# A change to a kernel

A Trainium2 kernel in Tile. Each change is traced through the code before it is run; then its result is given, and at the end why.

## The inputs

From the reference program:

~~~python
D_MODEL = 1024
BATCH = 1
SEQ = 512
DEPTH = 2
N_EVEN = (DEPTH + 1) // 2
N_ODD = DEPTH // 2
HG_HEADS = 4
HG_DK = 128
HG_DV = 128
HG_WIDTH = HG_HEADS * HG_DK
HG_CHUNK = 32
CV_CH = D_MODEL - HG_HEADS * HG_DV
CV_K = 31
IN_COLS = 4 * HG_WIDTH + 2 * CV_CH
POOL_WINDOWS = (2, 4, 8, 16)
POOL_GROUPS = len(POOL_WINDOWS)
POOL_CH = D_MODEL // POOL_GROUPS
MEM_LEN = 256
XA_HEADS = 4
XA_DH = D_MODEL // XA_HEADS
D_FF = -(-(8 * D_MODEL) // (3 * 256)) * 256
ALPHA = (2 * DEPTH) ** 0.25
BETA = (8 * DEPTH) ** -0.25
LN_EPS = 1e-5
RMS_EPS = 1e-6
N_A_LAYERS = DEPTH // 2
N_B_LAYERS = DEPTH - N_A_LAYERS
GLA_HEADS = 4
GLA_KEY_DIM = D_MODEL // 2
GLA_VAL_DIM = D_MODEL
GLA_HK = GLA_KEY_DIM // GLA_HEADS
GLA_HV = GLA_VAL_DIM // GLA_HEADS
GLA_GATE_RANK = 16
GLA_GATE_NORM = 16.0
GLA_CHUNK = 64
A_PROJ = 2 * GLA_KEY_DIM + 2 * GLA_VAL_DIM + GLA_GATE_RANK
SWA_HEAD_DIM = 64
SWA_Q_HEADS = D_MODEL // SWA_HEAD_DIM
SWA_GROUP = 8
SWA_KV_HEADS = SWA_Q_HEADS // SWA_GROUP
def setup_inputs(seed=0):
    out = dict(first_inputs(seed))
    for name, value in second_inputs(seed + 1).items():
        if name != "x":
            out[name + "_2"] = value
    return out
def setup_inputs(seed=0):
    import zlib
    import numpy as np
    out = dict(_drawn_inputs(seed))
    spreads = {}
    factors = {'lb_param': 4.502,
     'mem_ln_g': 8.0,
     'mem_ln_b': 3.469,
     'hg_norm_g': 8.0,
     'cv_b': 5.804,
     'cv_ln_g': 8.0,
     'cv_ln_b': 8.0,
     'pool_scale': 6.3,
     'a_onorm_2': 4.872,
     'kv_norm_2': 8.0,
     'b_sinks_2': 35.172,
     'ln_mlp_2': 3.784,
     'ln_final_2': 7.449}
    for name, (base, spread) in spreads.items():
        noise = np.random.default_rng([zlib.crc32(name.encode()), seed]).standard_normal(out[name].shape)
        drawn = base * np.exp(spread * noise) if base else spread * noise
        out[name] = __import__('jax').numpy.asarray(drawn.astype(out[name].dtype))
    for name, factor in factors.items():
        out[name] = (out[name] * factor).astype(out[name].dtype)
    return out
~~~

## The kernel

This version passes the check below.

~~~python
from contextlib import ExitStack, contextmanager
import numpy as np
import concourse.bass as bass
import concourse.bacc as bacc
import concourse.tile as tile
from concourse import mybir
from concourse.bass_utils import run_bass_kernel_spmd
F32 = mybir.dt.float32
F32R = mybir.dt.float32r
I32 = mybir.dt.int32
AF = mybir.ActivationFunctionType
ALU = mybir.AluOpType
AX = mybir.AxisListType
ALPHA = 4.0 ** 0.25
LN_EPS = 1e-5
RMS_EPS = 1e-6
HG_SCALE_KEYS = 128
D_FF = 2816
IDENT = 0
TRI = 128
REV = 256
DEC = 384
NCONST = 416
TRI_B = 416
REV_B = 544
NSHAPE = 672
HALVES = ((0, 1), (2, 3))
BIAS_W = 384
def shape_constants():
    c = np.zeros((128, NSHAPE), np.float32)
    i = np.arange(128)
    c[:, IDENT:IDENT + 128] = np.eye(128)
    for size, tri, rev in ((32, TRI, REV), (64, TRI_B, REV_B)):
        same = (i[:, None] // size) == (i[None, :] // size)
        c[:, tri:tri + 128] = same & (i[:, None] <= i[None, :])
        c[:, rev:rev + 128] = same & (i[:, None] > i[None, :])
    return c
def pool_bands():
    i, j = np.arange(128)[:, None], np.arange(128)[None, :]
    c = np.zeros((128, 4, 160), np.float32)
    for g, w in enumerate((2, 4, 8, 16)):
        band = (j >= i) & (j - i < w)
        c[:, g, :128] = band / w - (i == j)
        c[:, g, 128:144] = (band / np.minimum(j + 1, w) - (i == j))[:, :16]
        c[:, g, 144:160] = ((j + 128 - i < w) / w)[:, :16]
    return c
def bucket_onehot():
    m = np.arange(BIAS_W)
    dist = 255 - m
    n = np.maximum(dist, 0)
    large = 16 + (np.log(np.maximum(n, 1) / 16) / np.log(128 / 16) * 16).astype(np.int32)
    bucket = np.where(n < 16, n, np.minimum(large, 31)).astype(np.int32)
    valid = (dist >= 0) & (dist < 128)
    c = np.zeros((33, BIAS_W), np.float32)
    c[bucket[valid], m[valid]] = 1.0
    c[32, ~valid] = 1.0
    return c
class Net:
    def __init__(self, tc, a, ctx):
        self.tc, self.nc, self.a = tc, tc.nc, a
        pool = lambda name, bufs, **kw: ctx.enter_context(tc.tile_pool(name=name, bufs=bufs, **kw))
        self.const = pool("const", 1)
        self.wp = pool("wp", 4)
        self.rawp = pool("rawp", 7)
        self.big = pool("big", 14)
        self.work = pool("work", 2)
        self.small = pool("small", 4)
        self.mm = pool("mm", 5, space=bass.MemoryType.PSUM)
        self.aux = pool("aux", 3, space=bass.MemoryType.PSUM)
        self.n = 0
        nc = self.nc
        self.consts = self.const.tile([128, NCONST], F32, name="consts")
        nc.sync.dma_start(self.consts[:, :DEC], a["consts"][:, :DEC])
        self.ident = self.consts[:, IDENT:IDENT + 128]
        self.gains_T = self.const.tile([128, 40], F32, name="gains_T")
        self.half = self.const.tile([128, 8], F32, name="half")
        nc.gpsimd.memset(self.half, -0.5)
        self.r = []
        for t in range(4):
            self.r.append(self.const.tile([128, 1024], F32, name=f"r{t}"))
            nc.sync.dma_start(self.r[t], a["x"][0, t * 128:(t + 1) * 128, :])
            if t == 1:
                self.first = self.chunk(a["ab_w_in"][0], 2560, ahead=0)
    @contextmanager
    def later(self, by):
        p = self.tc.cur_priority
        self.tc.cur_priority = p + by
        yield
        self.tc.cur_priority = p
    def nm(self, s):
        self.n += 1
        return f"{s}_{self.n}"
    def slot(self, shape, dt=F32, name="s"):
        return self.big.tile(shape, dt, tag="big", name=self.nm(name))
    def wt(self, shape, tag, dt=F32, bufs=2):
        return self.work.tile(shape, dt, tag=tag, name=self.nm(tag), bufs=bufs)
    def st(self, shape, tag):
        if len(shape) == 3:
            return self.small.tile(shape, F32, tag="bn", name=self.nm(tag), bufs=4)
        t = self.small.tile([128, 8], F32, tag="st", name=self.nm(tag), bufs=16)
        return t[:, :shape[1]]
    def bank(self, shape):
        return self.mm.tile(shape, F32, tag="mm", name=self.nm("mm"))
    def xbank(self, shape):
        return self.aux.tile(shape, F32, tag="aux", name=self.nm("aux"))
    def bload(self, dst, ap):
        self.nc.sync.dma_start(dst, ap.unsqueeze(0).broadcast_to(list(dst.shape)))
    def bcast(self, ap, tag, width):
        t = self.work.tile([128, width], F32, tag=tag, name=self.nm(tag), bufs=2)
        self.bload(t, ap)
        return t
    def bslot(self, ap):
        t = self.slot([128, 1024], name="gain")
        self.bload(t, ap)
        return t
    def tmp(self):
        return self.wt([128, 512], "tmp", bufs=3)
    def split(self, hi, lo, src):
        self.nc.scalar.activation(hi, src, AF.Copy)
        self.nc.vector.tensor_tensor(lo, src, hi.bitcast(F32), ALU.subtract)
    def chunk(self, W, c0, w=512, k0=0, nk=8, ahead=150, gain=None, big=False):
        nc = self.nc
        units = []
        with self.tc.high_priority(offset=ahead):
            for k in range(k0, k0 + nk, 2):
                raw = self.rawp.tile([128, 2, w], F32, tag="raw", name=self.nm("raw"))
                nc.sync.dma_start(
                    raw, W[k * 128:(k + 2) * 128, c0:c0 + w].rearrange("(k p) c -> p k c", p=128))
                if big:
                    u = self.slot([128, 2, 2, w], F32R, "wb")
                else:
                    u = self.wp.tile([128, 2, 2, w], F32R, tag="w", name=self.nm("w"))
                if gain is None:
                    self.split(u[:, 0], u[:, 1], raw)
                else:
                    for i in range(2):
                        g = gain[:, k + i:k + i + 1]
                        nc.scalar.activation(u[:, 0, i], raw[:, i], AF.Identity, scale=g)
                        nc.vector.scalar_tensor_tensor(u[:, 1, i], raw[:, i], g, u[:, 0, i].bitcast(F32),
                                                       ALU.mult, ALU.subtract)
                units.append(u)
        return units
    def mm3(self, ps, lh, ll, rh, rl, start, stop):
        nc = self.nc
        nc.tensor.matmul(ps, lh, rh, start=start, stop=False)
        nc.tensor.matmul(ps, lh, rl, start=False, stop=False)
        nc.tensor.matmul(ps, ll, rh, start=False, stop=stop)
    def lin_a(self, xT, W, c0, evac, w=512, halves=False, width=512, **kw):
        units = kw.pop("units", None) or self.chunk(W, c0, w, **kw)
        nf = w // 128
        spans = [(0, width // 2), (width // 2, width)] if halves else [(0, width)]
        for t0, t1 in spans:
            ps = [self.bank([128, t1 - t0]) for _ in range(nf)]
            for k in range(8):
                u = units[k // 2]
                xh, xl = xT(k)
                for f in range(nf):
                    sl = slice(f * 128, f * 128 + 128)
                    self.mm3(ps[f], u[:, 0, k % 2, sl], u[:, 1, k % 2, sl],
                             xh[:, t0:t1], xl[:, t0:t1], k == 0, k == 7)
            for f in range(nf):
                evac(f, ps[f], t0, t1)
    def lin_out(self, xT, W, first, norm, nxt, k0=0, nk=8, between=None):
        split = 4 if between else 0
        ua = self.chunk(W, 0, 512, k0, nk)
        ps = [None] * 4
        if between:
            for t in range(4):
                ps[t] = self.bank([128, 512])
                self.mm_b(ps[t:t + 1], [t], xT, ua, range(split), nk)
            between()
        ub = self.chunk(W, 512, 512, k0, nk, big=True)
        ev = self.tail(512, first, norm, nxt())
        for half, t in ((0, 0), (1, 0), (0, 1), (1, 1), (0, 2), (0, 3), (1, 2), (1, 3)):
            if half == 0:
                p = ps[t] or self.bank([128, 512])
                self.mm_b([p], [t], xT, ua, range(split, nk), nk)
                self.resid(t, p, 0, first)
            else:
                p = self.bank([128, 512])
                self.mm_b([p], [t], xT, ub, range(nk), nk)
                ev(t, p)
    def mm_b(self, ps, tiles, xT, units, ks, nk):
        for k in ks:
            u = units[k // 2]
            xh, xl = xT(k)
            for i, t in enumerate(tiles):
                tk = slice(t * 128, t * 128 + 128)
                self.mm3(ps[i], xh[:, tk], xl[:, tk], u[:, 0, k % 2], u[:, 1, k % 2], k == 0, k == nk - 1)
    def lin_b(self, xT, W, c0, evac, w=512, k0=0, nk=8, groups=((0, 1, 2, 3),), **kw):
        units = self.chunk(W, c0, w, k0, nk, **kw)
        for tiles in groups:
            ps = [self.bank([128, w]) for _ in tiles]
            self.mm_b(ps, tiles, xT, units, range(nk), nk)
            for i, t in enumerate(tiles):
                evac(t, ps[i])
    def pair_view(self, hi, lo):
        return lambda k: (hi[k // 4][:, k % 4, :], lo[k // 4][:, k % 4, :])
    def new_xT(self, name="xT", n=2):
        hi = [self.slot([128, 4, 512], F32R, name + "h") for _ in range(n)]
        lo = [self.slot([128, 4, 512], F32R, name + "l") for _ in range(n)]
        return hi, lo
    def transpose4(self, src):
        ps = self.xbank([128, 4, 128])
        for j in range(4):
            self.nc.tensor.transpose(ps[:, j, :], src[:, j * 128:j * 128 + 128], self.ident)
        return ps
    def to_T(self, src, hi, lo, t, half):
        ps = self.transpose4(src)
        tk = slice(t * 128, t * 128 + 128)
        self.split(hi[half][:, :, tk], lo[half][:, :, tk], ps)
    def rstd(self, var, out, eps, scale=None):
        nc = self.nc
        n = out.shape[-1]
        if scale is None:
            nc.gpsimd.tensor_scalar(out, var, eps, None, ALU.add)
        else:
            nc.gpsimd.tensor_scalar(out, var, scale, eps, ALU.mult, ALU.add)
        nc.gpsimd.tensor_tensor(out, out, self.half[:, :n], ALU.pow)
    def ln_stats(self, parts, eps=LN_EPS):
        nc = self.nc
        st = self.st([128, len(parts), 6], "bn")
        for i, p in enumerate(parts):
            nc.vector.bn_stats(st[:, i, :], p)
        mv = self.st([128, 2], "mv")
        nc.vector.bn_aggr(mv, st)
        rs = self.st([128, 1], "rs")
        self.rstd(mv[:, 1:2], rs, eps)
        return mv, rs
    def ln_tile(self, x, g, b, dst=None):
        nc = self.nc
        dst = x if dst is None else dst
        mv, rs = self.ln_stats([x[:, :512], x[:, 512:]])
        nc.vector.scalar_tensor_tensor(dst, x, mv[:, 0:1], g, ALU.subtract, ALU.mult)
        nc.vector.scalar_tensor_tensor(dst, dst, rs[:, 0:1], b, ALU.mult, ALU.add)
    def resid(self, t, ps, c0, first=False):
        r = self.r[t][:, c0:c0 + 512]
        if first:
            self.nc.vector.scalar_tensor_tensor(r, r, ALPHA, ps, ALU.mult, ALU.add)
        else:
            self.nc.vector.tensor_tensor(r, r, ps, ALU.add)
    def hgrn_mixer(self):
        nc, a = self.nc, self.a
        W = a["ab_w_in"][0]
        hi, lo = self.new_xT()
        for t in range(4):
            for half in range(2):
                self.to_T(self.r[t][:, half * 512:half * 512 + 512], hi, lo, t, half)
        xT = self.pair_view(hi, lo)
        pack1 = self.slot([128, 4, 512], name="pack1")
        pack2 = self.slot([128, 4, 512], name="pack2")
        lb, om, hg, cg = (pack1[:, i, :] for i in range(4))
        cb = pack2[:, 2, :]
        cw, cwT = pack2[:, 3, 0:128], pack2[:, 3, 128:256]
        nc.gpsimd.dma_start(cw[0:124, :], a["cv_w"][0, :, 0, :].rearrange("j (c p) -> (j c) p", p=128))
        nc.gpsimd.dma_start(cw[124:128, :], a["cv_b"][0].rearrange("(c p) -> c p", p=128))
        cps = self.xbank([128, 128])
        nc.tensor.transpose(cps, cw, self.ident)
        nc.scalar.activation(cwT, cps, AF.Copy)
        u = self.slot([128, 4, 512], name="u")
        acc = self.slot([128, 4, 512], name="acc")
        def ev_gate(f, ps, t0, t1):
            nc.scalar.activation(u[:, f, t0:t1], ps, AF.Sigmoid)
        def ev_a(f, ps, t0, t1):
            nc.vector.tensor_tensor(u[:, f, t0:t1], u[:, f, t0:t1], ps, ALU.mult)
        self.lin_a(xT, W, 2560, ev_gate, halves=True, units=self.first)
        self.lin_a(xT, W, 2048, ev_a)
        mT = self.mem_T(0)
        lbr = self.slot([128, 3, 512], name="lbr")
        nc.gpsimd.dma_start(lbr, a["lb_param"].unsqueeze(0).broadcast_to([128, 3, 512]))
        nc.vector.tensor_tensor(om, lbr[:, 0], lbr[:, 1], ALU.max)
        nc.vector.tensor_tensor(om, om, lbr[:, 2], ALU.max)
        for i in range(3):
            nc.vector.tensor_tensor(lbr[:, i], lbr[:, i], om, ALU.subtract)
        nc.scalar.activation(lbr, lbr, AF.Exp)
        nc.vector.tensor_tensor(om, lbr[:, 0], lbr[:, 1], ALU.add)
        nc.vector.tensor_tensor(om, om, lbr[:, 2], ALU.add)
        nc.vector.reciprocal(om, om)
        nc.vector.tensor_tensor(lb, lbr[:, 0], om, ALU.mult)
        nc.vector.tensor_scalar(om, lb, -1.0, 1.0, ALU.mult, ALU.add)
        lf = self.slot([128, 4, 512], name="lf")
        kt = self.slot([128, 4, 512], name="kt")
        ke = self.slot([128, 4, 512], name="ke")
        def ev_f(t, ps):
            nc.scalar.activation(lf[:, t], ps, AF.Sigmoid)
            nc.scalar.activation(kt[:, t], ps, AF.Sigmoid, scale=-1.0)
            nc.vector.tensor_tensor(lf[:, t], lf[:, t], om, ALU.mult)
            nc.vector.tensor_tensor(lf[:, t], lf[:, t], lb, ALU.add)
            nc.vector.tensor_tensor(kt[:, t], kt[:, t], om, ALU.mult)
        self.lin_b(xT, W, 512, ev_f)
        v = self.slot([128, 4, 512], name="v")
        self.lin_b(xT, W, 1024, lambda t, ps: nc.scalar.activation(v[:, t], ps, AF.Copy))
        nc.scalar.activation(lf, lf, AF.Ln)
        with self.later(3000):
            self.conv(u, acc, cwT)
        qt = self.slot([128, 4, 512], name="qt")
        dec = pack2[:, 3, 256:320].rearrange("p (t h c) -> p t h c", t=4, h=4)
        for t in range(4):
            self.cums(t, lf[:, t], kt[:, t], ke[:, t], qt[:, t], dec[:, t], TRI, REV, 32)
        self.lin_b(xT, W, 0, lambda t, ps: nc.vector.tensor_tensor(qt[:, t], qt[:, t], ps, ALU.mult))
        self.kv_k(0, mT)
        self.kv_v(0, mT)
        g = self.slot([128, 4, 512], name="g")
        self.bload(hg, a["hg_norm_g"][0])
        def ev_g(t, ps):
            nc.scalar.activation(g[:, t], ps, AF.Silu)
            nc.gpsimd.tensor_tensor(g[:, t], g[:, t], hg, ALU.mult)
        self.masked = [pack2[:, i, :].rearrange("p (h t) -> p h t", h=4) for i in range(2)]
        nc.gpsimd.memset(pack2[:, 0:2, :], 0.0)
        col = lambda x: lambda t, h: x[:, t, h * 128:h * 128 + 128]
        self.recur(qt, kt, ke, col(v), dec, TRI, 32, 128, col(qt))
        self.lin_b(xT, W, 1536, ev_g, ahead=700)
        yh, yl = self.new_xT("yT")
        for t in range(4):
            nc.gpsimd.tensor_tensor(qt[:, t], qt[:, t], g[:, t], ALU.mult)
            self.to_T(qt[:, t, :], yh, yl, t, 0)
        self.bload(cg, a["cv_ln_g"][0])
        self.bload(cb, a["cv_ln_b"][0])
        def conv_norm():
            for t in range(4):
                ps = self.xbank([128, 4, 128])
                for f in range(4):
                    nc.tensor.transpose(ps[:, f, :], acc[:, f, t * 128:t * 128 + 128], self.ident)
                pf = ps.rearrange("p a b -> p (a b)")
                mv, rs = self.ln_stats([pf])
                cu = self.tmp()
                nc.vector.scalar_tensor_tensor(cu, pf, mv[:, 0:1], cg, ALU.subtract, ALU.mult)
                nc.vector.scalar_tensor_tensor(cu, cu, rs[:, 0:1], cb, ALU.mult, ALU.add)
                nc.scalar.activation(cu, cu, AF.Silu)
                self.to_T(cu, yh, yl, t, 1)
        lg, lb_ = self.gains("ln_mix", 0)
        yT = self.pair_view(yh, yl)
        Wo = a["ab_w_out"][0]
        self.lin_out(yT, Wo, True, (lg, lb_), self.next_split, between=conv_norm)
    def gains(self, name, l):
        return self.bcast(self.a[name + "_g"][l], "w4k", 1024), self.bcast(self.a[name + "_b"][l], "w4k", 1024)
    def tail(self, c0, first, norm, nxt):
        def ev(t, ps):
            self.resid(t, ps, c0, first)
            if norm is not None:
                self.ln_tile(self.r[t], *norm)
            nxt(t)
        return ev
    def next_split(self):
        hi, lo = self.hi, self.lo = self.new_xT()
        def nxt(t):
            for half in range(2):
                self.to_T(self.r[t][:, half * 512:half * 512 + 512], hi, lo, t, half)
        return nxt
    def next_pool(self):
        nc = self.nc
        hi, lo = self.pool = self.new_xT("pool")
        bands = self.slot([128, 4, 160], name="bands")
        nc.gpsimd.dma_start(bands, self.a["bands"])
        def nxt(t):
            for half in range(2):
                ps = self.xbank([128, 4, 128])
                for j in range(4):
                    g = 2 * half + j // 2
                    cols = slice(half * 512 + j * 128, half * 512 + j * 128 + 128)
                    if t == 0:
                        nc.tensor.matmul(ps[:, j, :16], self.r[0][:, cols], bands[:, g, 128:144], start=True, stop=True)
                        nc.tensor.matmul(ps[:, j, 16:], self.r[0][:, cols], bands[:, g, 16:128], start=True, stop=True)
                    else:
                        nc.tensor.matmul(ps[:, j, :], self.r[t][:, cols], bands[:, g, :128], start=True, stop=False)
                        nc.tensor.matmul(ps[:, j, :16], self.r[t - 1][:, cols], bands[:, g, 144:160],
                                         start=False, stop=True)
                tk = slice(t * 128, t * 128 + 128)
                self.split(hi[half][:, :, tk], lo[half][:, :, tk], ps)
        return nxt
    def rms_scale(self, t):
        ss = self.st([128, 1], "ss1")
        sq = self.zbuf()
        self.nc.scalar.activation(sq, self.r[t], AF.Square, accum_out=ss)
        rs = self.st([128, 1], "rs")
        self.rstd(ss, rs, RMS_EPS, 1.0 / 1024)
        return rs, sq
    def zbuf(self):
        return self.slot([128, 1024], name="z")
    def load_gains(self):
        nc, a = self.nc, self.a
        rows = self.tmp()[:40, :128]
        for i, g in enumerate((a["ln_mix_2"][0], a["ln_mix_2"][1], a["ln_mlp_2"][0], a["ln_mlp_2"][1], a["kv_norm_2"])):
            nc.gpsimd.dma_start(rows[8 * i:8 * i + 8, :], g.rearrange("(k p) -> k p", p=128))
        ps = self.xbank([128, 40])
        nc.tensor.transpose(ps, rows, self.ident[:40, :40])
        nc.scalar.activation(self.gains_T, ps, AF.Copy)
    def gain(self, i):
        return self.gains_T[:, 8 * i:8 * i + 8]
    def next_unit(self):
        hi, lo = self.hi, self.lo = self.new_xT()
        def nxt(t):
            rs, z = self.rms_scale(t)
            self.nc.scalar.activation(z, self.r[t], AF.Identity, scale=rs)
            for half in range(2):
                self.to_T(z[:, half * 512:half * 512 + 512], hi, lo, t, half)
        return nxt
    def next_out(self, g, out):
        def nxt(t):
            rs, z = self.rms_scale(t)
            self.nc.vector.scalar_tensor_tensor(z, self.r[t], rs, g, ALU.mult, ALU.mult)
            self.nc.sync.dma_start(out[0, t * 128:(t + 1) * 128, :], z)
        return nxt
    def conv(self, u, acc, cwT):
        nc = self.nc
        for lag in range(31):
            for f in range(4):
                col = cwT[:, 4 * (30 - lag) + f:4 * (30 - lag) + f + 1]
                bias = cwT[:, 124 + f:125 + f]
                src, dst = u[:, f, :512 - lag], acc[:, f, lag:]
                if lag == 0:
                    (nc.gpsimd if f == 3 else nc.vector).tensor_scalar(dst, src, col, bias, ALU.mult, ALU.add)
                elif f == 3:
                    p = self.wt([128, 512], "conv", bufs=1)[:, lag:]
                    nc.scalar.activation(p, src, AF.Identity, scale=col)
                    nc.gpsimd.tensor_tensor(dst, dst, p, ALU.add)
                else:
                    nc.vector.scalar_tensor_tensor(dst, src, col, dst, ALU.mult, ALU.add)
    def cums(self, t, lf, kt, ke, qt, dec, tri, rev, size, scale=1.0):
        nc = self.nc
        pb = self.xbank([128, 512])
        nc.tensor.matmul(pb, self.consts[:, tri:tri + 128], lf, start=True, stop=True)
        pr = self.xbank([128, 512])
        nc.tensor.matmul(pr, self.consts[:, rev:rev + 128], lf, start=True, stop=True)
        nc.scalar.activation(qt, pb, AF.Exp, scale=scale)
        nc.scalar.activation(ke, pr, AF.Exp, scale=scale)
        nc.vector.tensor_tensor(ke, ke, kt, ALU.mult)
        nc.scalar.activation(lf, pb, AF.Exp, scale=-scale)
        nc.vector.tensor_tensor(kt, kt, lf, ALU.mult)
        pd = self.transpose4(qt)
        nc.vector.tensor_copy(dec, pd[:, :, size - 1::size])
    def recur(self, qt, kt, ke, vh, dec, tri, size, dv, out):
        states = {}
        po = self.bank([128, 512 // dv, dv])
        def intra(t):
            states[t] = self.advance(t, qt, kt, ke, vh, dec, states.get(t - 1), tri, size, dv)
            return states[t]
        self.staged(range(4), intra, lambda t, got: self.readout(t, got, states.get(t - 1), vh, size, dv, out, po))
    def advance(self, t, qt, kt, ke, vh, dec, before, tri, size, dv):
        nc = self.nc
        nch = 128 // size
        ps = self.transpose4(qt[:, t, :])
        qT = self.tmp().rearrange("p (h t) -> p h t", h=4)
        nc.scalar.activation(qT, ps, AF.Copy)
        ps = self.transpose4(kt[:, t, :])
        kT = self.tmp().rearrange("p (h t) -> p h t", h=4)
        nc.scalar.activation(kT, ps, AF.Copy)
        sc = self.xbank([128, 4, 128])
        for h in range(4):
            nc.tensor.matmul(sc[:, h, :], kT[:, h, :], qT[:, h, :], start=True, stop=True)
        P = self.masked[t % 2]
        mask = self.consts[:, tri:tri + 128].bitcast(I32).unsqueeze(1).broadcast_to([128, 4, 128])
        nc.vector.copy_predicated(P, mask, sc)
        new = self.slot([128, nch, 4, dv], name="S")
        per = 512 // dv
        for c in range(nch):
            rows = slice(c * size, c * size + size)
            for h0 in range(0, 4, per):
                d = self.xbank([128, per, dv])
                for h in range(h0, h0 + per):
                    nc.tensor.matmul(d[:, h - h0, :], ke[rows, t, h * 128:h * 128 + 128], vh(t, h)[rows, :],
                                     start=True, stop=True)
                for h in range(h0, h0 + per):
                    p = new[:, c - 1, h, :] if c else None if before is None else before[0][:, nch - 1, h, :]
                    if p is None:
                        nc.vector.tensor_copy(new[:, c, h, :], d[:, h - h0, :])
                    else:
                        nc.vector.scalar_tensor_tensor(new[:, c, h, :], p, dec[:, t, h, c:c + 1], d[:, h - h0, :],
                                                       ALU.mult, ALU.add)
        return new, qT, P
    def readout(self, t, got, before, vh, size, dv, out, po):
        nc = self.nc
        nch = 128 // size
        per = 512 // dv
        new, qT, P = got
        if before is None:
            zero = self.wt([128, 256], "w4k", bufs=2)[:, :dv]
            nc.gpsimd.memset(zero, 0.0)
        for h0 in range(0, 4, per):
            for h in range(h0, h0 + per):
                o = po[:, h - h0, :]
                starts = [zero if before is None else before[0][:, nch - 1, h, :]]
                starts += [new[:, c, h, :] for c in range(nch - 1)]
                nc.tensor.matmul(o, P[:, h, :], vh(t, h), start=True, stop=False)
                for c in range(nch):
                    rows = slice(c * size, c * size + size)
                    nc.tensor.matmul(o[rows, :], qT[:, h, rows], starts[c], start=False, stop=True)
            ss = self.st([128, per], "ss")
            sq = self.wt([128, 512], "conv", bufs=1)[:, :dv]
            for h in range(h0, h0 + per):
                nc.scalar.activation(sq, po[:, h - h0, :], AF.Square, accum_out=ss[:, h - h0:h - h0 + 1])
            rs = self.st([128, per], "rso")
            self.rstd(ss, rs, RMS_EPS, 1.0 / dv)
            for h in range(h0, h0 + per):
                nc.scalar.activation(out(t, h), po[:, h - h0, :], AF.Identity, scale=rs[:, h - h0:h - h0 + 1])
    def mem_norm(self):
        nc, a = self.nc, self.a
        g = self.bcast(a["mem_ln_g"], "w4k", 1024)
        b = self.bcast(a["mem_ln_b"], "w4k", 1024)
        m = self.slot([128, 2, 1024], name="mem")
        nc.sync.dma_start(m, a["mem"][0].rearrange("(t p) c -> p t c", p=128))
        memT = self.slot([128, 8, 256], name="memT")
        for t in range(2):
            self.ln_tile(m[:, t, :], g, b)
            for half in range(2):
                ps = self.transpose4(m[:, t, half * 512:half * 512 + 512])
                nc.scalar.activation(memT[:, half * 4:half * 4 + 4, t * 128:t * 128 + 128], ps, AF.Copy)
        nc.sync.dma_start(a["memT"], memT)
        return memT
    def mem_T(self, l):
        nc, a = self.nc, self.a
        if l == 0:
            memT = self.mem_norm()
        else:
            memT = self.slot([128, 8, 256], name="memT")
            nc.sync.dma_start(memT, a["memT"])
        mh = self.slot([128, 8, 256], F32R, "mh")
        ml = self.slot([128, 8, 256], F32R, "ml")
        self.split(mh, ml, memT)
        return lambda k: (mh[:, k, :], ml[:, k, :])
    def kv_k(self, l, mT):
        K = self.K = self.slot([128, 8, 256], name="K")
        for c in range(2):
            self.lin_a(mT, self.a["xa_wk"][l], c * 512, lambda f, ps, t0, t1: self.nc.scalar.activation(
                K[:, c * 4 + f, :], ps, AF.Copy), width=256)
    def kv_v(self, l, mT):
        V = self.V = self.slot([128, 2, 1024], name="V")
        for c in range(2):
            self.lin_b(mT, self.a["xa_wv"][l], c * 512, lambda t, ps: self.nc.scalar.activation(
                V[:, t, c * 512:c * 512 + 512], ps, AF.Copy), groups=((0, 1),))
    def cross(self, l):
        nc, a = self.nc, self.a
        xT = self.pair_view(self.hi, self.lo)
        qh, ql = self.new_xT("q")
        Kh = self.slot([128, 8, 256], F32R, "Kh")
        Kl = self.slot([128, 8, 256], F32R, "Kl")
        Vh = self.slot([128, 2, 1024], F32R, "Vh")
        Vl = self.slot([128, 2, 1024], F32R, "Vl")
        def q_proj(c):
            def ev_q(f, ps, t0, t1):
                self.split(qh[c][:, f, t0:t1], ql[c][:, f, t0:t1], ps)
            self.lin_a(xT, a["xa_wq"][l], c * 512, ev_q, halves=(c == 0), ahead=150 + 300 * c)
        def probs(c):
            ph = self.slot([128, 2, 2, 512], F32R, "ph")
            pl = self.slot([128, 2, 2, 512], F32R, "pl")
            def soft(t):
                tk = slice(t * 128, t * 128 + 128)
                sc = self.xbank([128, 2, 256])
                for j in range(2):
                    for d in range(2):
                        self.mm3(sc[:, j, :], qh[c][:, 2 * j + d, tk], ql[c][:, 2 * j + d, tk],
                                 Kh[:, 4 * c + 2 * j + d, :], Kl[:, 4 * c + 2 * j + d, :], d == 0, d == 1)
                mx = self.st([128, 2], "mx")
                nc.vector.reduce_max(mx, sc, axis=AX.X)
                nc.vector.tensor_scalar(mx, mx, -1.0 / 16, None, ALU.mult)
                e = self.tmp().rearrange("p (j m) -> p j m", j=2)
                sm = self.st([128, 2], "sm")
                for j in range(2):
                    nc.scalar.activation(e[:, j, :], sc[:, j, :], AF.Exp, bias=mx[:, j:j + 1], scale=1.0 / 16,
                                         accum_out=sm[:, j:j + 1])
                nc.vector.reciprocal(sm, sm)
                for j in range(2):
                    nc.vector.tensor_scalar(e[:, j, :], e[:, j, :], sm[:, j:j + 1], None, ALU.mult)
                return e
            def turn(t, e):
                tk = slice(t * 128, t * 128 + 128)
                ps = self.transpose4(e.rearrange("p a b -> p (a b)"))
                self.split(ph[:, :, :, tk], pl[:, :, :, tk], ps.rearrange("p (j m) t -> p j m t", j=2))
            self.staged(range(4), soft, turn)
            return ph, pl
        oh, ol = [None] * 2, [None] * 2
        def apply(c, ph, pl):
            oh[c] = self.slot([128, 4, 512], F32R, "oh")
            ol[c] = self.slot([128, 4, 512], F32R, "ol")
            for j in range(2):
                for d in range(2):
                    ps = self.bank([128, 512])
                    col = slice((2 * c + j) * 256 + d * 128, (2 * c + j) * 256 + d * 128 + 128)
                    for mt in range(2):
                        self.mm3(ps, Vh[:, mt, col], Vl[:, mt, col], ph[:, j, mt, :], pl[:, j, mt, :],
                                 mt == 0, mt == 1)
                    self.split(oh[c][:, 2 * j + d, :], ol[c][:, 2 * j + d, :], ps)
        q_proj(0)
        self.split(Kh, Kl, self.K)
        self.split(Vh, Vl, self.V)
        p0 = probs(0)
        q_proj(1)
        p1 = probs(1)
        apply(0, *p0)
        self.out_proj(a["xa_wo"][l], oh, ol, lambda: apply(1, *p1), True, self.gains("ln_xa", l), self.next_split)
    def staged(self, units, first, second):
        prev = None
        for u in units:
            got = first(u)
            if prev is not None:
                second(*prev)
            prev = (u, got)
        second(*prev)
    def out_proj(self, W, oh, ol, between, first, norm, nxt):
        oT = self.pair_view(oh, ol)
        self.lin_out(oT, W, first, norm, nxt, between=between)
    def pool_mixer(self):
        nc, a = self.nc, self.a
        ph, pl = self.pool
        sc = self.slot([128, 2, 512], name="psc").rearrange("p a b -> p (a b)")
        self.bload(sc, a["pool_scale"][0])
        mT = self.mT
        units = []
        with self.tc.high_priority(offset=150):
            for g in range(4):
                raw = self.rawp.tile([128, 2, 256], F32, tag="raw", name=self.nm("raw"))
                nc.sync.dma_start(raw, a["pool_w"][0, g].rearrange("(k p) c -> p k c", p=128))
                u = self.wp.tile([128, 2, 2, 256], F32R, tag="w", name=self.nm("w"))
                nc.vector.tensor_tensor(raw, raw, sc[:, g * 256:g * 256 + 256].unsqueeze(1).broadcast_to([128, 2, 256]),
                                        ALU.mult)
                self.split(u[:, 0], u[:, 1], raw)
                units.append(u)
        lg, lb = self.gains("ln_mix", 1)
        ev = self.tail(512, True, (lg, lb), self.next_split())
        for t in range(4):
            tk = slice(t * 128, t * 128 + 128)
            for c in range(2):
                ps = self.bank([128, 2, 256])
                for j in range(2):
                    for k in range(2):
                        u = units[2 * c + j]
                        self.mm3(ps[:, j, :], ph[c][:, 2 * j + k, tk], pl[c][:, 2 * j + k, tk],
                                 u[:, 0, k], u[:, 1, k], k == 0, k == 1)
                y = ps.rearrange("p a b -> p (a b)")
                if c == 0:
                    self.resid(t, y, 0, True)
                else:
                    ev(t, y)
        self.kv_v(1, mT)
    def ffn(self, l, nxt):
        nc, a = self.nc, self.a
        xT = self.pair_view(self.hi, self.lo)
        lg, lb = self.gains("ln_ffn", l)
        first = True
        for b0, bw in ((0, 1024), (1024, 1024), (2048, 768)):
            nch = -(-bw // 512)
            hh, hl = self.new_xT("hid", nch)
            for c in range(nch):
                w = min(512, bw - c * 512)
                sg = self.slot([128, 4, 512], name="sg")
                self.lin_a(xT, a["ffn_wg"][l], b0 + c * 512,
                           lambda f, ps, t0, t1: nc.scalar.activation(sg[:, f, t0:t1], ps, AF.Silu),
                           w=w, halves=(first and c == 0))
                def ev_up(f, ps, t0, t1):
                    s = sg[:, f, t0:t1]
                    nc.vector.tensor_tensor(s, s, ps, ALU.mult)
                    self.split(hh[c][:, f, t0:t1], hl[c][:, f, t0:t1], s)
                self.lin_a(xT, a["ffn_wu"][l], b0 + c * 512, ev_up, w=w)
            hT = self.pair_view(hh, hl)
            last = b0 + bw == D_FF
            kw = dict(k0=b0 // 128, nk=bw // 128)
            f0 = first
            if last:
                if l == 0:
                    self.mT = self.mem_T(1)
                else:
                    self.gla_prepare()
                self.lin_out(hT, a["ffn_wd"][l], f0, (lg, lb), nxt, **kw)
            else:
                self.lin_b(hT, a["ffn_wd"][l], 0, lambda t, ps: self.resid(t, ps, 0, f0), **kw)
                self.lin_b(hT, a["ffn_wd"][l], 512, lambda t, ps: self.resid(t, ps, 512, f0), **kw)
            first = False
    def gla_prepare(self):
        nc, a = self.nc, self.a
        W = a["a_w_in_2"][0]
        nc.gpsimd.dma_start(self.consts[:, TRI:TRI + 256], a["consts"][:, TRI_B:TRI_B + 256])
        pack = self.slot([128, 4, 512], name="pack")
        wg = pack[:32, 2, :]
        glT = pack[:32, 3, :]
        raw = self.rawp.tile([128, 8, 16], F32, tag="raw", name=self.nm("raw"))
        nc.gpsimd.dma_start(raw, W[:, 3072:3088].rearrange("(k p) c -> p k c", p=128))
        wz = self.slot([128, 2, 8, 128], F32R, "wz")
        nc.gpsimd.memset(wz.bitcast(F32), 0.0)
        g0 = self.gain(0).unsqueeze(2).broadcast_to([128, 8, 16])
        nc.vector.tensor_tensor(raw, raw, g0, ALU.mult)
        self.split(wz[:, 0, :, :16], wz[:, 1, :, :16], raw)
        nc.gpsimd.memset(wg, 0.0)
        nc.gpsimd.memset(glT, 1.0)
        nc.gpsimd.dma_start(wg[0:16, :], a["a_w_gk2_2"][0])
        nc.gpsimd.dma_start(wg[16:17, :], a["a_b_gk_2"])
        nc.gpsimd.memset(pack[:, 0:2, :], 0.0)
        self.pre = pack, wg, glT, wz
    def gla(self):
        nc, a = self.nc, self.a
        W = a["a_w_in_2"][0]
        xT = self.pair_view(self.hi, self.lo)
        g0 = self.gain(0)
        pack, wg, glT, wz = self.pre
        for t0 in (0, 256):
            ps = self.bank([128, 256])
            for k in range(8):
                xh, xl = xT(k)
                self.mm3(ps, wz[:, 0, k], wz[:, 1, k], xh[:, t0:t0 + 256], xl[:, t0:t0 + 256], k == 0, k == 7)
            nc.scalar.activation(glT[:16, t0:t0 + 256], ps[:16, :], AF.Copy)
        lf = self.slot([128, 4, 512], name="lf")
        for t in range(4):
            ps = self.xbank([128, 512])
            nc.tensor.matmul(ps, glT[:, t * 128:t * 128 + 128], wg, start=True, stop=True)
            e = self.tmp()
            nc.scalar.activation(e, ps, AF.Abs)
            nc.scalar.activation(e, e, AF.Exp, scale=-1.0)
            nc.scalar.activation(e, e, AF.Ln, bias=1.0)
            nc.vector.scalar_tensor_tensor(lf[:, t], ps, 0.0, e, ALU.min, ALU.subtract)
        kt = self.slot([128, 4, 512], name="kt")
        ke = self.slot([128, 4, 512], name="ke")
        qt = self.slot([128, 4, 512], name="qt")
        dec = self.consts[:, DEC:DEC + 32].rearrange("p (t h c) -> p t h c", t=4, h=4)
        self.lin_b(xT, W, gain=g0, c0=512, evac=lambda t, ps: nc.scalar.activation(kt[:, t], ps, AF.Copy), groups=HALVES)
        for t in range(4):
            self.cums(t, lf[:, t], kt[:, t], ke[:, t], qt[:, t], dec[:, t], TRI, REV, 64, scale=1.0 / 16)
        self.lin_b(xT, W, gain=g0, c0=0, evac=lambda t, ps: nc.vector.scalar_tensor_tensor(
            qt[:, t], ps, 128.0 ** -0.5, qt[:, t], ALU.mult, ALU.mult))
        v = [self.slot([128, 4, 512], name="v") for _ in range(2)]
        for c in range(2):
            self.lin_b(xT, W, gain=g0, c0=1024 + 512 * c, evac=lambda t, ps: nc.scalar.activation(v[c][:, t], ps, AF.Copy))
        on = self.bcast(a["a_onorm_2"][0], "w4k", 256)
        self.masked = [pack[:, i, :].rearrange("p (h t) -> p h t", h=4) for i in range(2)]
        vh = lambda t, h: v[h // 2][:, t, (h % 2) * 256:(h % 2) * 256 + 256]
        self.recur(qt, kt, ke, vh, dec, TRI, 64, 256, vh)
        g = [self.slot([128, 4, 512], name="g") for _ in range(2)]
        for c in range(2):
            def ev_g(t, ps):
                nc.scalar.activation(g[c][:, t], ps, AF.Silu)
                gv = g[c][:, t].rearrange("p (h d) -> p h d", h=2)
                nc.gpsimd.tensor_tensor(gv, gv, on.unsqueeze(1).broadcast_to([128, 2, 256]), ALU.mult)
            self.lin_b(xT, W, gain=g0, c0=2048 + 512 * c, evac=ev_g, ahead=700)
        yh, yl = self.new_xT("yT")
        for c in range(2):
            for t in range(4):
                nc.gpsimd.tensor_tensor(v[c][:, t], v[c][:, t], g[c][:, t], ALU.mult)
                self.to_T(v[c][:, t], yh, yl, t, c)
        yT = self.pair_view(yh, yl)
        Wo = a["a_w_out_2"][0]
        self.lin_out(yT, Wo, False, None, self.next_unit)
    def mlp(self, l, nxt):
        nc, a = self.nc, self.a
        xT = self.pair_view(self.hi, self.lo)
        for b in range(4):
            hh, hl = self.new_xT("hid")
            for c in range(2):
                def ev_up(f, ps, t0, t1):
                    u = self.tmp()[:, :t1 - t0]
                    nc.scalar.activation(u, ps, AF.Relu)
                    nc.vector.tensor_tensor(u, u, u, ALU.mult)
                    self.split(hh[c][:, f, t0:t1], hl[c][:, f, t0:t1], u)
                self.lin_a(xT, a["w_up_2"][l], b * 1024 + c * 512, ev_up, halves=(b == 0 and c == 0),
                           gain=self.gain(2 + l))
            hT = self.pair_view(hh, hl)
            kw = dict(k0=b * 8, nk=8)
            if b == 3:
                self.lin_out(hT, a["w_down_2"][l], False, None, nxt, **kw)
            else:
                self.lin_b(hT, a["w_down_2"][l], 0, lambda t, ps: self.resid(t, ps, 0), **kw)
                self.lin_b(hT, a["w_down_2"][l], 512, lambda t, ps: self.resid(t, ps, 512), **kw)
    def rel_bias(self):
        nc, a = self.nc, self.a
        tab = self.tmp()
        nc.gpsimd.memset(tab[:64, :16], -1e30)
        nc.gpsimd.dma_start(tab[:32, :16], a["rel_table_2"])
        oh = tab[:33, 128:128 + BIAS_W]
        nc.gpsimd.dma_start(oh, a["onehot"])
        ps = self.xbank([16, BIAS_W])
        nc.tensor.matmul(ps, tab[:33, :16], oh, start=True, stop=True)
        rv = self.tmp()[:16, :BIAS_W]
        nc.scalar.activation(rv, ps, AF.Copy)
        nc.gpsimd.dma_start(a["rv"], rv)
        nc.gpsimd.dma_start(a["rep"], a["rv"].unsqueeze(1).broadcast_to([16, 128, BIAS_W]))
    def swa(self):
        nc, a = self.nc, self.a
        xT = self.pair_view(self.hi, self.lo)
        free = self.consts[:, TRI:TRI + 48]
        gk, gq = self.gain(4), self.gain(1)
        sink, nsink = (free[:, i:i + 16].rearrange("p (j e i) -> p j e i", j=2, e=2) for i in (16, 32))
        for j in range(2):
            for e in range(2):
                nc.gpsimd.dma_start(sink[:, j, e, :], a["b_sinks_2"][0, 8 * j + e:8 * j + 8:2].unsqueeze(0).broadcast_to([128, 4]))
        nc.vector.tensor_scalar(nsink, sink, -1.0, None, ALU.mult)
        kd = self.slot([128, 4, 2, 2, 64], name="kd")
        vz = [self.slot([128, 4, 2, 192], F32R, "vz") for _ in range(2)]
        for z in vz:
            nc.gpsimd.memset(z.bitcast(F32), 0.0)
        def ev_kv(t, ps):
            pk = ps[:, 0:128].rearrange("p (j d) -> p j d", j=2)
            for e in range(2):
                nc.scalar.activation(kd[:, t, :, e, :], pk, AF.Copy)
            self.split(vz[0][:, t, :, 64:128], vz[1][:, t, :, 64:128],
                       ps[:, 128:256].rearrange("p (j d) -> p j d", j=2))
        self.lin_b(xT, a["w_kv_2"], 0, ev_kv, w=256, groups=HALVES, gain=gk)
        K = self.slot([128, 2, 2, 512], F32R, "K")
        for j in range(2):
            ps = self.xbank([128, 4, 128])
            for t in range(4):
                nc.tensor.transpose(ps[:, t, :], kd[:, t, j].rearrange("p e d -> p (e d)"), self.ident)
            self.split(K[:, j, 0, :], K[:, j, 1, :], ps.rearrange("p t q -> p (t q)"))
        qh, ql = [None] * 2, [None] * 2
        oh, ol = [None] * 2, [None] * 2
        def q_proj(j):
            qh[j] = self.slot([128, 4, 512], F32R, "qh")
            ql[j] = self.slot([128, 4, 512], F32R, "ql")
            self.lin_a(xT, a["b_w_q_2"][0], 512 * j, lambda f, ps, t0, t1: self.split(
                qh[j][:, f, t0:t1], ql[j][:, f, t0:t1], ps), gain=gq, ahead=150 + 900 * j)
        def attend(j):
            bias = self.load_bias(j)
            oh[j] = self.slot([128, 4, 512], F32R, "oh")
            ol[j] = self.slot([128, 4, 512], F32R, "ol")
            self.swa_heads(j, qh[j], ql[j], K, vz, bias, sink, nsink, oh[j], ol[j])
        self.ring = [self.slot([128, 2, 2, 4, 128], F32R, "pT") for _ in range(2)]
        q_proj(0)
        attend(0)
        q_proj(1)
        def second():
            with self.later(-400):
                attend(1)
        Wo = a["b_w_out_2"][0]
        self.out_proj(Wo, oh, ol, second, False, None, self.next_unit)
    def load_bias(self, j):
        rep = self.a["rep"]
        bias = self.slot([128, 2, 4, 256], name="bias")
        for e in range(2):
            src = bass.AP(rep.tensor, rep.offset + (8 * j + e) * 128 * BIAS_W + 127,
                          [[BIAS_W - 1, 128], [2 * 128 * BIAS_W, 4], [1, 256]])
            self.nc.gpsimd.dma_start(bias[:, e], src)
        return bias
    def swa_heads(self, j, qh, ql, K, vz, bias, sink, nsink, oh, ol):
        nc = self.nc
        po = self.bank([128, 4, 128])
        nc.tensor.matmul(po[:, 0, :1], self.ident, self.ident[:, :1], start=True, stop=True)
        def keys(t):
            k0 = max(t - 1, 0) * 128
            return (k0, 0, 256) if t else (k0, 128, 128)
        def soft(u):
            t, e = u
            tk = slice(t * 128, t * 128 + 128)
            k0, off, n = keys(t)
            rows = slice(64 * e, 64 * e + 64)
            s = self.wt([128, 4, 256], "w4k", bufs=2)
            for i in range(0, 4, 2):
                ps = self.xbank([128, 2, 256])
                for d in range(2):
                    self.mm3(ps[:, d, :], qh[rows, i + d, tk], ql[rows, i + d, tk],
                             K[rows, j, 0, k0:k0 + 256], K[rows, j, 1, k0:k0 + 256], True, True)
                nc.vector.scalar_tensor_tensor(s[:, i:i + 2, :n], ps[:, :, :n], 0.125,
                                               bias[:, e, i:i + 2, off:off + n], ALU.mult, ALU.add)
            mx = self.st([128, 4], "mx4")
            nc.vector.reduce_max(mx, s[:, :, :n], axis=AX.X)
            nc.vector.scalar_tensor_tensor(mx, mx, -1.0, nsink[:, j, e], ALU.mult, ALU.min)
            sm = self.st([128, 4], "sm4")
            for h in range(4):
                nc.scalar.activation(s[:, h, :n], s[:, h, :n], AF.Exp, bias=mx[:, h:h + 1],
                                     accum_out=sm[:, h:h + 1])
            nc.vector.tensor_tensor(mx, mx, sink[:, j, e], ALU.add)
            nc.scalar.activation(mx, mx, AF.Exp)
            nc.vector.tensor_tensor(sm, sm, mx, ALU.add)
            nc.vector.reciprocal(sm, sm)
            for h in range(4):
                if h < 2:
                    nc.vector.tensor_scalar(s[:, h, :n], s[:, h, :n], sm[:, h:h + 1], None, ALU.mult)
                else:
                    nc.scalar.activation(s[:, h, :n], s[:, h, :n], AF.Identity, scale=sm[:, h:h + 1])
            return s
        def apply(u, s):
            t, e = u
            tk = slice(t * 128, t * 128 + 128)
            k0, off, n = keys(t)
            nk = n // 128
            p = self.ring[e]
            for kt in range(nk):
                ps = self.xbank([128, 4, 128])
                for i in range(4):
                    nc.tensor.transpose(ps[:, i, :], s[:, i, kt * 128:kt * 128 + 128], self.ident)
                self.split(p[:, 0, kt], p[:, 1, kt], ps)
            c = slice(64, 192) if e == 0 else slice(0, 128)
            for kt in range(nk):
                kb = k0 // 128 + kt
                self.mm3(po, vz[0][:, kb, j, c], vz[1][:, kb, j, c], p[:, 0, kt], p[:, 1, kt],
                         kt == 0 and e == 0, kt == nk - 1 and e == 1)
            if e == 1:
                self.split(oh[:, :, tk], ol[:, :, tk], po)
        self.staged([(t, e) for t in range(4) for e in range(2)], soft, apply)
def body(tc, a, out, stop=None):
    nc = tc.nc
    a = dict(a)
    a["rv"] = nc.dram_tensor("rv", (16, BIAS_W), F32, kind="Internal").ap()
    a["rep"] = nc.dram_tensor("rep", (16, 128, BIAS_W), F32, kind="Internal").ap()
    a["memT"] = nc.dram_tensor("memT", (128, 8, 256), F32, kind="Internal").ap()
    with ExitStack() as ctx:
        net = Net(tc, a, ctx)
        def dump():
            for t in range(4):
                nc.sync.dma_start(out[0, t * 128:(t + 1) * 128, :], net.r[t])
        net.hgrn_mixer()
        if stop == "mix0":
            return dump()
        net.cross(0)
        if stop == "xa0":
            return dump()
        net.ffn(0, net.next_pool)
        if stop == "ffn0":
            return dump()
        net.kv_k(1, net.mT)
        net.load_gains()
        net.pool_mixer()
        if stop == "mix1":
            return dump()
        net.cross(1)
        if stop == "xa1":
            return dump()
        net.ffn(1, net.next_unit)
        if stop == "ffn1":
            return dump()
        net.gla()
        if stop == "gla":
            return dump()
        net.mlp(0, net.next_unit)
        if stop == "mlp0":
            return dump()
        net.rel_bias()
        net.swa()
        if stop == "swa":
            return dump()
        net.mlp(1, lambda: net.next_out(net.bslot(a["ln_final_2"]), out))
_INS = [
    "x", "mem", "lb_param", "mem_ln_g", "mem_ln_b", "ab_w_in", "hg_norm_g", "cv_w", "cv_b", "cv_ln_g", "cv_ln_b",
    "ab_w_out", "pool_w", "pool_scale", "ln_mix_g", "ln_mix_b", "xa_wq", "xa_wk", "xa_wv", "xa_wo", "ln_xa_g",
    "ln_xa_b", "ffn_wg", "ffn_wu", "ffn_wd", "ln_ffn_g", "ln_ffn_b", "a_w_in_2", "a_w_gk2_2", "a_b_gk_2",
    "a_onorm_2", "a_w_out_2", "kv_norm_2", "w_kv_2", "b_w_q_2", "b_sinks_2", "b_w_out_2", "rel_table_2",
    "ln_mix_2", "ln_mlp_2", "w_up_2", "w_down_2", "ln_final_2",
]
def kernel(**inputs):
    nc = bacc.Bacc("TRN2", target_bir_lowering=False, num_devices=1)
    arrays = {name: np.ascontiguousarray(inputs[name]) for name in _INS}
    arrays["consts"] = shape_constants()
    arrays["onehot"] = bucket_onehot()
    arrays["bands"] = pool_bands()
    aps = {name: nc.dram_tensor(f"in_{name}", v.shape, mybir.dt.from_np(v.dtype), kind="ExternalInput").ap()
           for name, v in arrays.items()}
    out = nc.dram_tensor("out_y", (1, 512, 1024), F32, kind="ExternalOutput").ap()
    with tile.TileContext(nc, schedule_with_timeline_sim=True) as tc:
        body(tc, aps, out)
    r = run_bass_kernel_spmd(nc, [{f"in_{name}": v for name, v in arrays.items()}], core_ids=[0])
    return r.results[0]["out_y"]
~~~

## The check

Each version is built for the chip and then run in the instruction-level simulator with its race detector on. The run must end, and the outputs must be finite and agree with the reference within bounds. A version can fail by a data race, a semaphore race, a deadlock, NaN or inf, wrong values, a read of memory that it has not written, or a refusal by the build. The simulator fills memory that was never written with NaN and refuses most reads of bytes that still belong to an earlier tile. Tile gives a tile its slot at its first write; tiles of one tag take their slots in the order in which the code first writes them, while other ready work may be reordered; a deadlock over slots is found when the kernel is built.

## Change 1, to the kernel above

~~~diff
--- before.py
+++ after.py
@@ -62,7 +62,7 @@
         self.const = pool("const", 1)
         self.wp = pool("wp", 4)
         self.rawp = pool("rawp", 7)
-        self.big = pool("big", 14)
+        self.big = pool("big", 13)
         self.work = pool("work", 2)
         self.small = pool("small", 4)
         self.mm = pool("mm", 5, space=bass.MemoryType.PSUM)
~~~

### Trace

1. The single hunk sets `self.big = pool("big", 13)` where it was 14. It touches tag `"big"`, shared by `slot`, `new_xT`, `bslot`, `zbuf` and `chunk(..., big=True)`. No shape, bank or index changes, and SBUF use falls by one slot.

2. A slot is taken at a tile's first write and freed after its last access. The question: must 14 tiles ever be live at a point where every release depends on the 14th? Each `new_xT()` gives 4 tiles.

3. `hgrn_mixer`, in first-write order:
- hi/lo, 4 tiles, read until `lin_b(xT, W, 1536, ev_g)`: 4.
- pack2 (`cw` DMA): 5. u: 6.
- `mem_T(0)`: mem 7, memT 8, mh 9, ml 10. mem and memT free: 8.
- lbr 9, pack1 (`om`) 10, lbr frees: 9.
- lf 10, kt 11, v 12, acc (`conv`, lag 0) 13.

4. `cums` at t=0 writes `activation(qt, pb, AF.Exp)`, the 14th tile, then `ke`, the 15th. That exceeds the passing 14, so earlier releases must exist. u frees when `conv` ends, which needs only acc, cwT and the `"conv"` work tile. With 14 slots, qt gets the last slot and ke waits for u. That resolves the count.

5. With 13 slots: acc takes the 13th, `conv` finishes, u frees and qt takes that slot. The holders are then hi0, hi1, lo0, lo1, pack2, mh, ml, pack1, lf, kt, v, acc, qt: 13. `activation(ke, pr, AF.Exp)` needs one of them to free.

6. Each holder's last access:
- hi/lo: `lin_b(xT, W, 1536, ev_g)`. `ev_g` writes g, first written after ke. Four `mm` banks of five could hold those matmuls without evacuation, which step 9 tests.
- mh, ml: `kv_k(0, mT)` and `kv_v(0, mT)`, whose evacuations write K and V, both after ke.
- lf: `activation(lf, pb, AF.Exp, scale=-scale)` for all four t.
- kt, qt, v, pack2: `recur`, which reads `ke[rows, t, ...]`.
- acc, pack1: `conv_norm`, whose `to_T(cu, yh, yl, t, 1)` needs tiles later than ke.

7. Can lf free without ke? Each `cums` trip writes the `aux` tiles pb, pr, pd in order, with 3 slots. pr is read only by the ke activation, so it stays held. pb is read by the qt and lf activations, and pd by the `dec` copy; neither needs ke, so both free if ready work passes the blocked instruction.
- t=0: pr0 held, 2 banks left. pb0 frees, pd0 frees.
- t=1: pb1 and pr1 take both. pb1 frees, pd1 uses that bank and frees.
- t=2: pb2 takes the last bank and frees after its two reads. pr2 takes it. All three banks now hold pr0, pr1, pr2.
- pd2 gets no bank, so pb3, next in tag order, gets none. `lf[:, 3]` is never read, and lf stays held.

8. Can mh and ml free without K or V? `kv_k` makes two `lin_a` calls, each with `ps = [self.bank(...) for _ in range(nf)]` and nf=4. The banks of `lin_b(xT, W, 0, ...)` come first; their evacuation multiplies `qt[:, t]`. For t=3 that needs `activation(qt, pb)` from pb3, which step 7 shows is blocked. One `mm` bank stays held, and four remain. `kv_k` at c=0 takes those four, and their evacuation into K needs a big slot behind ke. c=1 gets no bank, so mh and ml stay held.

9. hi/lo: the `ev_g` banks come later in `mm` tag order than the blocked `kv_k` banks, so those matmuls never start. That route is shut as well.

10. A check of the same point with 14 slots: qt is the 14th, u frees and ke takes the slot, lf frees after t=3 for K, and V needs one more. At that point the holders are hi/lo 4, pack2, mh, ml, pack1, kt, v, acc, qt, ke, K: 14. V's evacuations wait, but `kv_v` has two calls of two banks each, which fit in five. So mh and ml free without V. The passing version thus runs with no spare slot, which agrees with the count of step 5.

11. Later phases are not counted, since the build meets this point first. Slot reuse is ordered by releases, so a smaller pool brings no stale read or race.

12. Weighing up: ke waits for a big slot, and every one of the 13 holders waits on ke directly, through the `aux` banks, or through the `mm` banks. Only the order of first writes, the last accesses, what each instruction must wait for and the slot counts enter the argument, so it holds on every schedule. The forecast is a deadlock over slots, found when the kernel is built.

Verdict before the run: it deadlocks (chance of passing: 4 in 100).

### Result

The version deadlocked.

~~~text
DeadlockException: Deadlock detected!
Tile w4k_268_2148 (needed by I-2149, InstDMACopy from kernel.py::107) is waiting for a slot of tag 'w4k' of pool 'work' (bufs=2); all of that tag's slots are held by w4k_214_1732, w4k_267_2146.
Tile w_160_1347 (needed by I-1348, InstActivation from kernel.py::119) is waiting for a slot of tag 'w' of pool 'wp' (bufs=4); all of that tag's slots are held by w_148_1223, w_150_1228, w_152_1233, w_154_1238.
Tile raw_178_1485 (needed by I-1486, InstDMACopy from kernel.py::127) is waiting for a slot of tag 'raw' of pool 'rawp' (bufs=7); all of that tag's slots are held by raw_159_1345, raw_161_1350, raw_163_1355, raw_165_1360, raw_172_1470, raw_174_1475, raw_176_1480.
Tile ke_65_584 (needed by I-1041, InstActivation from kernel.py::426) is waiting for a slot of tag 'big' of pool 'big' (bufs=13); all of that tag's slots are held by acc_25_180, kt_64_583, lf_63_582, mh_60_565, ml_61_566, pack1_21_172, pack2_22_173, qt_121_1035, v_78_725, xTh_10_113, xTh_9_112, xTl_11_114, xTl_12_115.
Tile aux_129_1068 (needed by I-1069, InstMatmult from kernel.py::424) is waiting for a slot of tag 'aux' of pool 'aux' (bufs=3); all of that tag's slots are held by aux_123_1038, aux_126_1053, aux_128_1066.
Tile mm_158_1244 (needed by I-1254, InstMatmult from kernel.py::145) is waiting for a slot of tag 'mm' of pool 'mm' (bufs=5); all of that tag's slots are held by mm_144_1118, mm_145_1119, mm_155_1241, mm_156_1242, mm_157_1243.
If the tiles on a line above must be live at the same time, raise bufs= for their tag or give some of them another tag.
  line 943, in kernel: with tile.TileContext(nc, schedule_with_timeline_sim=True) as tc:
~~~

## Trying a fix

Steps 5 to 9 found this: `ke_65_584` waits for a `big` slot, all 13 held, `qt_121_1035` among them. `aux_129_1068` and `mm_158_1244` show the blocked bank routes. A repair must store `ke` in `lf` and, against step 10's fourteenth tile, free `hi`/`lo` before K.

~~~diff
--- before.py
+++ after.py
@@ -281,5 +281,5 @@
         lf = self.slot([128, 4, 512], name="lf")
         kt = self.slot([128, 4, 512], name="kt")
-        ke = self.slot([128, 4, 512], name="ke")
+        ke = lf
         def ev_f(t, ps):
             nc.scalar.activation(lf[:, t], ps, AF.Sigmoid)
@@ -299,6 +299,4 @@
             self.cums(t, lf[:, t], kt[:, t], ke[:, t], qt[:, t], dec[:, t], TRI, REV, 32)
         self.lin_b(xT, W, 0, lambda t, ps: nc.vector.tensor_tensor(qt[:, t], qt[:, t], ps, ALU.mult))
-        self.kv_k(0, mT)
-        self.kv_v(0, mT)
         g = self.slot([128, 4, 512], name="g")
         self.bload(hg, a["hg_norm_g"][0])
@@ -306,9 +304,11 @@
             nc.scalar.activation(g[:, t], ps, AF.Silu)
             nc.gpsimd.tensor_tensor(g[:, t], g[:, t], hg, ALU.mult)
+        self.lin_b(xT, W, 1536, ev_g)
+        self.kv_k(0, mT)
+        self.kv_v(0, mT)
         self.masked = [pack2[:, i, :].rearrange("p (h t) -> p h t", h=4) for i in range(2)]
         nc.gpsimd.memset(pack2[:, 0:2, :], 0.0)
         col = lambda x: lambda t, h: x[:, t, h * 128:h * 128 + 128]
         self.recur(qt, kt, ke, col(v), dec, TRI, 32, 128, col(qt))
-        self.lin_b(xT, W, 1536, ev_g, ahead=700)
         yh, yl = self.new_xT("yT")
         for t in range(4):
@@ -426,6 +426,7 @@
         nc.scalar.activation(ke, pr, AF.Exp, scale=scale)
         nc.vector.tensor_tensor(ke, ke, kt, ALU.mult)
-        nc.scalar.activation(lf, pb, AF.Exp, scale=-scale)
-        nc.vector.tensor_tensor(kt, kt, lf, ALU.mult)
+        e = self.tmp()
+        nc.scalar.activation(e, pb, AF.Exp, scale=-scale)
+        nc.vector.tensor_tensor(kt, kt, e, ALU.mult)
         pd = self.transpose4(qt)
         nc.vector.tensor_copy(dec, pd[:, :, size - 1::size])
~~~

`cums` now ends at 13 tiles. The four gate banks fit in five, so `hi`/`lo` free before `g`, K and V; `recur` then holds 10 plus three S tiles. The scratch uses `tmp`, whose readers need no big slot. In `swa`, `ol` is a fourteenth tile, but `po` plus the four banks of `q_proj(1)` fit in five and free `hi`/`lo`. The risk is a miscount in one of the later phases; a pass is likely. Chance of passing: 85 in 100.

The patched version passed the check.

The run confirms that 13 `big` slots suffice with both edits; it was not run on a chip, and it tested neither edit alone, nor the forecast's counts. The patch cures the fault. "The scratch uses `tmp`, whose readers need no big slot" holds for the new tile `e` in `cums`, read only by the product into `kt`; other `tmp` tiles have readers that write `big` tiles, as `to_T(cu, yh, yl, t, 1)` does. "A repair must store `ke` in `lf`" is too strong: other ways to free a slot exist. It gives up `ahead=700` and the gate projection's place after `recur`, and `cums` now shares the three `tmp` buffers. `gla` keeps its own `ke` tile.

## Why change 1 failed

By the check's statement, a tile takes its slot at its first write, and tiles of one tag are first written in code order. A slot is held until the tile's last access. A cycle follows when the next tile's writer must run before any holder can free. Before the change, the slot that u left went to `ke`, with `qt` in the fourteenth; nothing else broke the cycle.

Two bank routes close as follows. At t=2, the `pr` matmul gets no `aux` bank, so the in-place write to `lf[:, 2]` must wait for it and `pb` stays held. Likewise the write over `qt[:, 2]` waits for the transposes into `pd`, so two `mm` banks likely stay held and `kv_k` gets only three.

On a chip. The build stops while the instructions are being ordered, so no program exists and nothing reaches a chip.

The trace in hindsight. Step 5 decided it: its 13 holders match the message, and ke is the waiter. Step 7's "All three banks now hold pr0, pr1, pr2" is false against the message: the holders are likely pr0, pr1 and pb2, and pr2 waits. The step's "pb2 takes the last bank and frees after its two reads" is the error: the second read, `activation(lf, pb, AF.Exp, scale=-scale)`, overwrites `lf[:, 2]`, which the `pr` matmul must read first. Step 6 is also false on lf: its last access is `tensor_tensor(kt, kt, lf, ALU.mult)`, which overwrites kt and so waits for `tensor_tensor(ke, ke, kt, ALU.mult)`, tying lf's release to ke directly. Step 6 is false on qt and pack2 too: qt is last read by `to_T(qt[:, t, :], yh, yl, t, 0)` and pack2, through `cb`, by `conv_norm`. Both tiles are also used by `recur`, so they still wait on ke. Step 8's "One `mm` bank stays held, and four remain" is false: two stay held, `kv_k` takes three, and its fourth waits. Steps 7 and 8 allowed more progress than the code permits, so their conclusions stand: lf, mh and ml stay held. Step 11's uncounted phases played no part in the failure, and the patched version got through them with 13 slots.

To carry over. When `bufs` of a shared Tile tag is lowered, list that tag's tiles in first-write order and check each point where the slots run out. For the tile without a slot, follow each holder's last access, the earlier reads that an overwriting instruction must wait for, and the slots of the other pools, to see whether its release waits on that tile. The build deadlocks when every holder's release does.
